# A change to a kernel

A Trainium2 kernel in raw Bass. Each change is traced through the code before it is run; then its result is given, and at the end why.

## The inputs

From the reference program:

~~~python
D_MODEL = 1024
BATCH = 1
SEQ = 256
DEPTH = 2
ATTN_HEAD_DIM = 64
ATTN_HEADS = D_MODEL // 256
ATTN_V_DIM = 2 * ATTN_HEAD_DIM
ATTN_QK_WIDTH = ATTN_HEADS * 2 * ATTN_HEAD_DIM
ATTN_V_WIDTH = ATTN_HEADS * ATTN_V_DIM
Q_BLOCK = 128
ROPE_THETA = 10000.0
SSM_GROUP_CH = 16
SSM_GROUPS = D_MODEL // 32
SSM_WIDTH = SSM_GROUPS * SSM_GROUP_CH
SSM_STATE = 64
SSM_DT_MIN = 1e-3
SSM_DT_MAX = 1e-1
N_BRANCHES = 2
OFF_K = ATTN_QK_WIDTH
OFF_V = OFF_K + ATTN_QK_WIDTH
OFF_U = OFF_V + ATTN_V_WIDTH
OFF_G = OFF_U + SSM_WIDTH
IN_WIDTH = OFF_G + N_BRANCHES * D_MODEL
D_FF = 256 * ((8 * D_MODEL // 3 + 255) // 256)
N_EXPERTS = 8
TOP_K = 2
MOE_BLOCK = 256
RMS_EPS = 1e-6
kernel_name = "hybrid_diffattn_s5_moe_encoder"
_drawn_inputs = setup_inputs
def setup_inputs(seed: int = 0) -> dict:
    key = jax.random.key(seed)
    ks = iter(jax.random.split(key, 40))
    f32 = jnp.float32
    n_dense = (DEPTH + 1) // 2
    n_moe = DEPTH // 2
    def nrm(shape, scale):
        return jax.random.normal(next(ks), shape, f32) * scale
    def gain(shape):
        return 1.0 + nrm(shape, 0.02)
    ssm_p = (DEPTH, 2, SSM_GROUPS, SSM_STATE)
    n_idx = jnp.arange(SSM_STATE, dtype=f32)
    return {
        "x": nrm((BATCH, SEQ, D_MODEL), 1.0),
        "norm_mix": gain((DEPTH, D_MODEL)),
        "w_in": nrm((DEPTH, D_MODEL, IN_WIDTH), D_MODEL ** -0.5),
        "attn_lambda": nrm((DEPTH, 4, ATTN_HEAD_DIM), 0.1),
        "attn_subln": gain((DEPTH, ATTN_V_DIM)),
        "ssm_lam_re": -0.5 + nrm(ssm_p, 0.01),
        "ssm_lam_im": math.pi * n_idx + nrm(ssm_p, 0.01),
        "ssm_log_dt": jax.random.uniform(next(ks), (DEPTH, 2, SSM_GROUPS), f32,
                                         math.log(SSM_DT_MIN), math.log(SSM_DT_MAX)),
        "ssm_b_re": nrm((DEPTH, 2, SSM_GROUPS, SSM_STATE, SSM_GROUP_CH), (2 * SSM_GROUP_CH) ** -0.5),
        "ssm_b_im": nrm((DEPTH, 2, SSM_GROUPS, SSM_STATE, SSM_GROUP_CH), (2 * SSM_GROUP_CH) ** -0.5),
        "ssm_c_re": nrm((DEPTH, 2, SSM_GROUPS, SSM_GROUP_CH, SSM_STATE), (2 * SSM_STATE) ** -0.5),
        "ssm_c_im": nrm((DEPTH, 2, SSM_GROUPS, SSM_GROUP_CH, SSM_STATE), (2 * SSM_STATE) ** -0.5),
        "ssm_d": nrm((DEPTH, SSM_WIDTH), 1.0),
        "w_glu": nrm((DEPTH, SSM_WIDTH, SSM_WIDTH), SSM_WIDTH ** -0.5),
        "w_branch": nrm((DEPTH, N_BRANCHES, ATTN_V_WIDTH, D_MODEL), ATTN_V_WIDTH ** -0.5),
        "w_out": nrm((DEPTH, D_MODEL, D_MODEL), D_MODEL ** -0.5),
        "norm_ffn": gain((DEPTH, D_MODEL)),
        "ffn_w1": nrm((n_dense, D_MODEL, D_FF), D_MODEL ** -0.5),
        "ffn_w3": nrm((n_dense, D_MODEL, D_FF), D_MODEL ** -0.5),
        "ffn_w2": nrm((n_dense, D_FF, D_MODEL), D_FF ** -0.5),
        "moe_router": nrm((n_moe, D_MODEL, N_EXPERTS), D_MODEL ** -0.5),
        "moe_w1": nrm((n_moe, N_EXPERTS, D_MODEL, D_FF), D_MODEL ** -0.5),
        "moe_w3": nrm((n_moe, N_EXPERTS, D_MODEL, D_FF), D_MODEL ** -0.5),
        "moe_w2": nrm((n_moe, N_EXPERTS, D_FF, D_MODEL), D_FF ** -0.5),
        "norm_final": gain((D_MODEL,)),
    }
def setup_inputs(seed=0):
    import zlib
    import numpy as np
    out = dict(_drawn_inputs(seed))
    spreads = {}
    factors = {}
    for name, (base, spread) in spreads.items():
        noise = np.random.default_rng([zlib.crc32(name.encode()), seed]).standard_normal(out[name].shape)
        drawn = base * np.exp(spread * noise) if base else spread * noise
        out[name] = __import__('jax').numpy.asarray(drawn.astype(out[name].dtype))
    for name, factor in factors.items():
        out[name] = (out[name] * factor).astype(out[name].dtype)
    return out
~~~

## The kernel

This version passes the check below. Parts that the changes do not touch are left out, as marked.

~~~python
import math
import concourse.bass as bass
from concourse import mybir
from contextlib import ExitStack
P = 128
SEQ, D = 256, 1024
TH = SEQ // P
KD = D // P
HEADS, HD = 4, 64
WA = HEADS * 2 * HD
NGATE = 2
IN_WIDTH = 4 * WA + NGATE * D
D_FF = 2816
# ... lines 14 to 18 left out
TW = 2048
RAWS, SPLITS = 11, 3
FC = 256
NCH = D_FF // FC
MIX_TILES, FFN_TILES = 25, 3 * NCH
T_FFN0 = MIX_TILES
T_MIX1 = T_FFN0 + FFN_TILES
# ... lines 26 to 70 left out
class Order:
    def __init__(self, eng, sem):
        self.eng, self.sem, self.n, self.turn, self.per = eng, sem, 0, None, 0
    def step(self, ins):
        ins.then_inc(self.sem, 1)
        self.n += 1
        self.eng.wait_ge(self.sem, self.n if self.turn is None else self.turn * self.per + self.n)
# ... lines 78 to 84 left out
def build(nc, x, norm_mix, w_in, attn_lambda, attn_subln, ssm_lam_re, ssm_lam_im, ssm_log_dt, ssm_b_re, ssm_b_im,
# ... lines 86 to 89 left out
    MUL, ADD, SUB = ALU.mult, ALU.add, ALU.subtract
    ctx = ExitStack()
    with ctx:
        def sb(name, shape, dt=f32):
            return ctx.enter_context(nc.sbuf_tensor(name, shape, dt))
        def sem(name):
            return ctx.enter_context(nc.semaphore(name))
        raw = sb("raw", [P, RAWS, TW])
        hi = sb("hi", [P, SPLITS, TW], f32r)
        lo = sb("lo", [P, SPLITS, TW], f32r)
        at_hi = sb("at_hi", [P, KD, SEQ], f32r)
        at_lo = sb("at_lo", [P, KD, SEQ], f32r)
        ht_hi = sb("ht_hi", [P, 2, SEQ], f32r)
        ht_lo = sb("ht_lo", [P, 2, SEQ], f32r)
# ... lines 104 to 116 left out
        sum_ready, y_half, xn_scaled, whole_inv = sem("sum_ready"), sem("y_half"), sem("xn_scaled"), sem("whole_inv")
# ... lines 118 to 168 left out
        banks = [ctx.enter_context(nc.psum_tensor(f"bank{i}", [P, 512], f32)) for i in range(8)]
        PJ, PY, PV, TR = banks[0:2], banks[2:4], banks[4:6], banks[6:8]
        raw_full = [sem(f"raw_full{i}") for i in range(RAWS)]
        hi_ready, lo_ready, tile_used = sem("hi_ready"), sem("lo_ready"), sem("tile_used")
# ... lines 173 to 179 left out
        tr_full = sem("tr_full")
        tr_free = [sem("tr_free0"), sem("tr_free1")]
        at_hi_ready, at_lo_ready = sem("at_hi_ready"), sem("at_lo_ready")
# ... lines 183 to 200 left out
        h_full, g_ready, h_done, ht_tr, ht_hi_ready, ht_lo_ready = (sem("h_full"), sem("g_ready"), sem("h_done"), sem("ht_tr"),
                                                                    sem("ht_hi_ready"), sem("ht_lo_ready"))
# ... lines 203 to 228 left out
        def moe_full_value(j, turn):
            s = moe_slot(j)
            base = raw_uses(s, T_MOE) if s < 3 else 0
            first = min(i for i in range(FFN_TILES) if moe_slot(i) == s)
# ... lines 233 to 289 left out
        cols = piece(256, 48).rearrange("p (a t e) -> p a t e", a=2, t=2)
# ... lines 291 to 392 left out
        def _(sp):
# ... lines 394 to 397 left out
            def load(slot, parts):
                for dst, src in parts:
                    sp.dma_start(dst, src).then_inc(raw_full[slot], 16)
            def split_k(slot, w, k0, c0, n):
                kk = TW // n
                dst = raw[:, slot, :].rearrange("p (k c) -> p k c", c=n)
                src = w[k0 * P:(k0 + kk) * P, c0:c0 + n].rearrange("(k p) c -> p k c", p=P)
                return [(dst[:, h * kk // 2:(h + 1) * kk // 2, :], src[:, h * kk // 2:(h + 1) * kk // 2, :]) for h in range(2)]
            def ffn_parts(slot, kind, c, w1, w3, w2):
# ... lines 407 to 409 left out
                dst = raw[:, slot, :].rearrange("p (k w c) -> p k w c", w=2, c=FC)
# ... lines 411 to 413 left out
            def static_tile(t, parts):
                slot = raw_slot(t)
                if t >= 3:
                    sp.wait_ge(lo_ready, t - 2)
                load(slot, parts(slot))
            def expert_tile(j, here, after):
# ... lines 420 to 423 left out
                if kind[0] == "k":
                    k0 = 0 if kind == "ka" else KD // 2
                    dst = raw[:, s, :].rearrange("p (k w c) -> p k w c", w=2, c=FC)
# ... lines 427 to 467 left out
            with sp.Fori(0, NCH - 1) as c:
                for i, (kind, ahead) in enumerate((("a", 1), ("b", 1), ("c", 0))):
                    slot = raw_slot(T_FFN0 + 2 + i)
                    sp.wait_ge(lo_ready, 3 * c + (T_FFN0 + 2 + i - 2))
                    if kind == "c":
                        dst = raw[:, slot, :].rearrange("p (f c) -> p f c", c=D)
                        for f in range(2):
                            sp.dma_start(dst[:, f, :], f2[bass.ds(c * FC + f * P, P), :]).then_inc(raw_full[slot], 16)
                    else:
                        k0 = 0 if kind == "a" else 4
                        dst = raw[:, slot, :].rearrange("p (k w c) -> p k w c", w=2, c=FC)
                        for j, w in enumerate((f1, f3)):
                            src = w[k0 * P:(k0 + 4) * P, bass.ds(c * FC + FC, FC)].rearrange("(k p) c -> p k c", p=P)
                            sp.dma_start(dst[:, :, j, :], src).then_inc(raw_full[slot], 16)
            static_tile(T_MIX1 - 1, lambda s: ffn_parts(s, "c", NCH - 1, f1, f3, f2))
            mixer(1)
            def expert(turn, here, after):
                for j in range(AHEAD, FFN_TILES + AHEAD):
# ... lines 486 to 490 left out
                    sp.wait_ge(lo_ready, turn * FFN_TILES + (T_MOE + j - RAWS + 1))
# ... lines 492 to 502 left out
            with sp.If(last > NE - 1):
                with sp.Fori(NE - 1, last) as b:
# ... lines 505 to 514 left out
        def _(pe):
            def mm(o, a, b, start, stop):
                return pe.matmul(o, a, b, start=start, stop=stop)
            def three(o, a_hi, a_lo, b_hi, b_lo, start, stop):
                mm(o, a_hi, b_hi, start, False)
                mm(o, a_hi, b_lo, False, False)
                return mm(o, a_lo, b_hi, False, stop)
            def open_turn(name):
# ... lines 523 to 525 left out
                return TR[n % 2]
# ... lines 527 to 532 left out
            def proj(t, l, i, k0, first, last, between=None, rows=None):
                pe.wait_ge(lo_ready, t + 1)
                s = t % SPLITS
                for th in range(TH):
                    if rows is not None:
                        pe.wait_ge(at_lo_ready, at_count(l, rows[0], 2 * th + rows[1]))
                    if first and i == PJ_PER_LAYER - 1:
                        pe.wait_ge(x_added, 8 * l + th + 1)
                    elif first and i > 0:
                        pe.wait_ge(pj_free[th], pj_read(l, i - 1))
                    for k in range(4):
                        m = three(PJ[th][:, :], at_hi[:, k0 + k, th * P:(th + 1) * P], at_lo[:, k0 + k, th * P:(th + 1) * P],
                                  hi[:, s, k * 512:(k + 1) * 512], lo[:, s, k * 512:(k + 1) * 512],
                                  first and k == 0, last and k == 3)
                    if last and th == 0:
                        m.then_inc(pj0_full, 1)
                    if between is not None and th == 0:
                        between()
                m.then_inc(tile_used, 1)
            def norm_t(l, kind, n):
                for th in range(TH):
                    pe.wait_ge(xn_ready, 8 * l + (0 if kind == "x" else 4) + 2 * n + th + 1)
                    transposes((l, kind, 2 * th + n), [xn[:, th, (4 * n + i) * P:(4 * n + i + 1) * P] for i in range(4)])
# ... lines 556 to 639 left out
            def scores(l, j, c):
                h, th = j // 2, j % 2
                bank = TR[TURN[(l, "sc", j)] % 2]
# ... lines 643 to 646 left out
                mm(bank[:, c * SEQ:(c + 1) * SEQ], q_t[c * HD:(c + 1) * HD, h, th * P:(th + 1) * P],
# ... lines 648 to 654 left out
            def head_out(l, j):
                bank, h = TR[TURN[(l, "o", j)] % 2], j // 2
                pe.wait_ge(wt_ready, 8 * l + j + 1)
                for i in range(2):
                    m = mm(bank[:, 2 * P:3 * P], wdiff_t[:, i, :], vreg[:, i, h * P:(h + 1) * P], i == 0, i == 1)
# ... lines 660 to 666 stand in the diff
                if l == 0:
                    pe.wait_ge(dve_par, 1)
                    transposes("par", [row(PACK + i) for i in range(7)])
                if l == 0:
                    raw_matrices()
# ... lines 672 to 715 left out
                for s in range(8):
# ... lines 717 to 725 left out
                    elif s < 7:
# ... lines 727 to 764 left out
                norm_t(l, "h", 0)
# ... lines 766 to 772 left out
            def up2(c, a_tile, a_slot, b_tile, b_slot):
                pe.wait_ge(lo_ready, a_tile + 1)
                if c is not None:
                    pe.wait_ge(h_done, c)
                else:
                    pe.wait_ge(at_lo_ready, at_count(0, "h", 2))
                for th in range(TH):
                    if c is None:
                        if th == 1:
                            norm_t(0, "h", 1)
                        pe.wait_ge(x_added, 3 + th)
                    for k in range(4):
                        m = three(PJ[th][:, :], at_hi[:, k, th * P:(th + 1) * P], at_lo[:, k, th * P:(th + 1) * P],
                                  hi[:, a_slot, k * 512:(k + 1) * 512], lo[:, a_slot, k * 512:(k + 1) * 512], k == 0, False)
                m.then_inc(tile_used, 1)
                if c is not None:
                    hidden_t2(c)
                else:
                    pe.wait_ge(at_lo_ready, at_count(0, "h", 3))
                pe.wait_ge(lo_ready, b_tile + 1)
                for th in range(TH):
                    for k in range(4):
                        m = three(PJ[th][:, :], at_hi[:, 4 + k, th * P:(th + 1) * P], at_lo[:, 4 + k, th * P:(th + 1) * P],
                                  hi[:, b_slot, k * 512:(k + 1) * 512], lo[:, b_slot, k * 512:(k + 1) * 512], False, k == 3)
                    if th == 0:
                        m.then_inc(h_full, 1)
                m.then_inc(tile_used, 1)
            def hidden_t2(done):
                pe.wait_ge(h_done, done)
                for th in range(TH):
                    for f in range(2):
# ... lines 804 to 810 stand in the diff
                    for th in range(TH):
                        for f in range(2):
# ... lines 813 to 830 stand in the diff
                    for k in range(4 * half, 4 * half + 4):
                        for i, a in enumerate((at_hi, at_lo)):
                            m = mm(PY[0][:, th * 16:(th + 1) * 16], a[:, k, th * P:(th + 1) * P], router_parts[:, k, :],
                                   k + th + i == 0, th + i == 2 and k == KD - 1)
                return m
            pe.wait_ge(at_lo_ready, at_count(1, "h", 2))
            pe.wait_ge(router_ready, 1)
            logits(0)
            norm_t(1, "h", 1)
# ... lines 840 to 850 left out
            def gather():
                for k in range(KD):
                    for th in range(TH):
                        m = mm(banks[4 + k // 4][:, (k % 4) * P:(k % 4 + 1) * P], xn[:, th, k * P:(k + 1) * P],
# ... lines 855 to 857 left out
            def slot_rows(b):
                pe.wait_ge(place_ready, b + 2)
                pe.wait_ge(gt_ready, b + 1)
                for th in range(TH):
                    m = mm(TR[1][:, 0:1], place[:, th, :], cst[:, C_ROW + th:C_ROW + th + 1], th == 0, th == 1)
                m.then_inc(slot_full, 1)
            def rows_t(b):
                pe.wait_ge(xg_in, b * 16 + 16)
                for k in range(KD):
                    m = pe.transpose(banks[4 + k // 4][:, (k % 4) * P:(k % 4 + 1) * P], xg[:, k * P:(k + 1) * P], ident)
                    if k % 4 == 3:
                        m.then_inc(xe_full, 1)
            def up(b, at, bank, half):
                s = (T_MOE + at) % SPLITS
                pe.wait_ge(lo_ready, b * FFN_TILES + (T_MOE + at + 1))
                for k in range(4):
                    m = three(bank[:, :], at_hi[:, 4 * half + k, 0:P], at_lo[:, 4 * half + k, 0:P],
                              hi[:, s, k * 512:(k + 1) * 512], lo[:, s, k * 512:(k + 1) * 512],
                              half == 0 and k == 0, half == 1 and k == 3)
                m.then_inc(tile_used, 1)
            def hidden_t(b, c):
                pe.wait_ge(h_done, b * NEC + (2 * NCH + c + 1))
                for f in range(h_width(c) // P):
                    m = pe.transpose(TR[0][:, f * P:(f + 1) * P], v_flat[:, f * P:(f + 1) * P], ident)
                m.then_inc(ht_tr, 1)
            def down(b, c, at, kind):
                s = (T_MOE + at) % SPLITS
                pe.wait_ge(lo_ready, b * FFN_TILES + (T_MOE + at + 1))
                pe.wait_ge(ht_lo_ready, b * NEC + (NCH + c + 1))
# ... lines 887 to 889 left out
                for f in range(2):
                    for n in range(2):
                        m = three(banks[2 + n][:, :], ht_rows_hi[:, f0 + f, :], ht_rows_lo[:, f0 + f, :],
                                  hi[:, s, f * D + n * 512:f * D + (n + 1) * 512],
                                  lo[:, s, f * D + n * 512:f * D + (n + 1) * 512],
                                  c % NEC == 0 and f0 + f == 0, c == NEC - 1 and f == 1)
                m.then_inc(tile_used, 1)
            def last_down(b):
                s = (T_MOE + FFN_TILES - 1) % SPLITS
                pe.wait_ge(lo_ready, b * FFN_TILES + (T_MOE + FFN_TILES))
                pe.wait_ge(ht_lo_ready, b * NEC + (NCH + NEC))
                for n in range(2):
                    for f in range(2):
                        m = three(banks[2 + n][:, :], ht_rows_hi[:, f, :], ht_rows_lo[:, f, :],
                                  hi[:, s, f * D + n * 512:f * D + (n + 1) * 512],
                                  lo[:, s, f * D + n * 512:f * D + (n + 1) * 512], False, f == 1)
                    m.then_inc(tail_half, 1)
            def last_combine(b):
                pe.wait_ge(gt_ready, b + 1)
                for n in range(2):
                    pe.wait_ge(tail_lo, n + 1)
                    for th in range(TH):
                        bank = comb_banks[2 * n + th]
                        mm(bank[:, :], gate_t[:, th, :], at_hi[:, 4 * n:4 * n + 4, P:2 * P], True, False)
                        mm(bank[:, :], gate_t[:, th, :], at_lo[:, 4 * n:4 * n + 4, P:2 * P], False, True).then_inc(tail_comb, 1)
            def place_numbers(b):
                for th in range(TH):
                    m = mm(TR[1][:, 0:3], place[:, th, :], numbers[:, :, th], th == 0, th == 1)
                m.then_inc(pg_full, 1)
            def place_t(b):
                for th in range(TH):
                    pe.transpose(TR[1][:, th * P:(th + 1) * P], place[:, th, :], ident)
                for th in range(TH):
                    m = mm(TR[1][:, TH * P:TH * P + 1], place[:, th, :], column[:, 1, th:th + 1], th == 0, th == 1)
                m.then_inc(pg_full, 1)
            def expert_step(b, c, final=False):
                for n, (kind, chunk) in enumerate(STEPS[c % NEC]):
# ... lines 927 to 929 left out
                    elif kind[:2] == "w2":
                        down(b, c, at, kind)
                    elif not (final and chunk == NEC):
                        if kind in ("w1a", "ka"):
                            if c == NEC - 1:
                                pe.wait_ge(h_done, b * NEC + (2 * NCH + c + 1))
                                pe.wait_ge(xe_lo_ready, 2 * b + 3)
                            else:
                                pe.wait_ge(g_ready, b * NEC + (2 * NCH + c + 1))
# ... lines 939 to 961 left out
            with pe.Fori(0, last) as b:
# ... lines 963 to 968 left out
        def _(act):
            own = Order(act, act_own)
            def split(t, full_sem, full, src, slot, after=True):
                act.wait_ge(full_sem, full)
                if after:
                    act.wait_ge(tile_used, t - (SPLITS - 1))
                act.activation(hi[:, slot, :], src, ACT.Copy).then_inc(hi_ready, 1)
            def split_moe(b, j):
                slot = moe_slot(j)
                split(b * FFN_TILES + (T_MOE + j), raw_full[slot], moe_full_value(j, b), raw[:, slot, :], (T_MOE + j) % SPLITS)
            def split_static(t):
                s = raw_slot(t)
                split(t, raw_full[s], 32 * (raw_uses(s, t) + 1), raw[:, s, :], t % SPLITS, t >= SPLITS)
            def at_part(l, kind, g, k0, kn, c0, scale=1.0):
                bank = wait_turn(act, (l, kind, g))
                act.activation(at_hi[:, k0:k0 + kn, c0:c0 + P], bank[:, 0:kn * P].rearrange("p (k c) -> p k c", k=kn),
# ... lines 985 to 1000 left out
            def evac(name, dst, bank_cols=512):
                bank = wait_turn(act, name)
                act.activation(dst, bank[:, 0:bank_cols], ACT.Copy).then_inc(tr_free[TURN[name] % 2], 1)
            def from_pj(l, i, tile, dst, func, scale=1.0, view=None):
                for th in range(TH):
                    if th == 0:
                        act.wait_ge(pj0_full, use(l, i) + 1)
                    else:
                        act.wait_ge(tile_used, tile + 1)
                    src = PJ[th][:, :] if view is None else view(PJ[th][:, :])
                    factor = scale(th) if callable(scale) else scale
                    act.activation(dst(th), src, func, scale=factor).then_inc(pj_free[th], 1)
# ... lines 1013 to 1018 left out
            def scale_second(l, j):
                act.wait_ge(factor_ready, 8 * l + j + 1)
                act.activation(second, TR[TURN[(l, "sc", j)] % 2][:, SEQ:2 * SEQ], ACT.Copy, scale=col(C1)).then_inc(second_scaled, 1)
# ... lines 1022 to 1034 left out
            def quarters(l, kind, n, scale=1.0):
                for th in range(TH):
                    at_part(l, kind, 2 * th + n, 4 * n, 4, th * P, scale)
# ... lines 1038 to 1069 left out
            def mixer(l):
                t = T_MIX[l]
                if l > 0:
                    quarters(l, "x", 0)
                    squares(0, 4)
                    squares(1, 6)
                else:
                    quarters(l, "x", 0)
# ... lines 1078 to 1090 left out
                quarters(l, "x", 1)
# ... lines 1092 to 1141 left out
                for th in range(TH):
                    act.wait_ge(chan_full, 2 * l + th + 1)
                    act.activation(at_hi[:, 4:8, th * P:(th + 1) * P], PV[th][:, :].rearrange("p (k s) -> p k s", k=4),
# ... lines 1145 to 1162 left out
                quarters(l, "m", 0, 0.5)
                split_static(t + 22)
                quarters(l, "m", 1, 0.5)
# ... lines 1166 to 1173 left out
                def ahead(i):
                    if l == 0:
                        split_static(t + 25 + i)
                    else:
                        split_moe(0, i)
                ahead(0)
                quarters(l, "h", 0)
                ahead(1)
                if l == 1:
# ... lines 1183 to 1188 stand in the diff
            def evac_heads(l, kind, th, dst):
                bank = wait_turn(act, (l, kind, th))
                act.activation(dst[:, :, th * P:(th + 1) * P], bank[:, :].rearrange("p (h s) -> p h s", h=HEADS), ACT.Copy,
                               scale=-(HD ** -0.5) if kind == "q" else 1.0).then_inc(tr_free[TURN[(l, kind, th)] % 2], 1)
            act.wait_ge(row_zero, 1)
# ... lines 1194 to 1197 left out
            act.wait_ge(rows_in, 48)
            act.activation(row(R_EDT)[:, 0:2], row(R_DT)[:, 0:2], ACT.Exp).then_inc(act_par, 1)
            mixer(0)
            def silu2(full0, used1):
                for th in range(TH):
# ... lines 1203 to 1230 stand in the diff
            act.activation(r_exp, r_diff, ACT.Exp).then_inc(gate_exp, 1)
            def gathered(n):
                for g in range(2):
                    act.wait_ge(xe_full, 2 * n + (g - 1))
                    act.activation(at_hi[:, 4 * g:4 * g + 4, 0:P], banks[4 + g][:, :].rearrange("p (k c) -> p k c", k=4),
                                   ACT.Copy).then_inc(xe_hi_ready, 1)
            def silu(b, c):
                act.wait_ge(tile_used, b * FFN_TILES + (T_MOE + gate_last(c) + 1))
                act.activation(v_flat[:, 0:h_width(c)], PJ[0][:, 0:h_width(c)], ACT.Silu).then_inc(g_ready, 1)
            def hidden_hi_of(b, c):
                act.wait_ge(ht_tr, b * NEC + (NCH + c + 1))
                act.activation(ht_rows_hi[:, 0:h_width(c) // P, :], TR[0][:, 0:h_width(c)].rearrange("p (f s) -> p f s", s=P),
                               ACT.Copy).then_inc(ht_hi_ready, 1)
            def result(b, used):
                act.wait_ge(tile_used, used)
# ... lines 1246 to 1252 left out
            def expert_step(b, c, final=False):
# ... lines 1254 to 1256 left out
                if c == 2 and final:
                    act.wait_ge(pg_full, b + 1)
                    act.activation(gate_t, TR[1][:, 0:SEQ].rearrange("p (t c) -> p t c", t=TH), ACT.Copy)
                    act.activation(place_gate, TR[1][:, SEQ:SEQ + 1], ACT.Copy).then_inc(gt_ready, 1)
# ... lines 1261 to 1280 left out
            with act.Fori(0, last) as b:
# ... lines 1282 to 1286 left out
            for n in range(2):
                act.wait_ge(tail_half, n + 1)
                act.activation(at_hi[:, 4 * n:4 * n + 4, P:2 * P], PY[n][:, :].rearrange("p (k c) -> p k c", k=4),
                               ACT.Copy, scale=place_gate).then_inc(tail_hi, 1)
            for n in range(2):
                for th in range(TH):
# ... lines 1293 to 1296 left out
                    if n == 1:
                        own.step(m)
                        act.wait_ge(var_ready, 5)
                        act.activation(col(RT + th), col(SS2 + th), ACT.Sqrt, bias=col(VAR + th),
                                       scale=1.0 / D).then_inc(tail_root, 1)
                if n == 0:
                    own.step(m)
                    act.activation(col(VAR, 2), col(SS, 2), ACT.Copy, scale=1.0 / D, bias=EPS).then_inc(var_ready, 1)
# ... lines 1305 to 1309 left out
        def _(dve):
            own = Order(dve, dve_own)
            tt, ts, stt = dve.tensor_tensor, dve.tensor_scalar, dve.scalar_tensor_tensor
            def split(t, slot, src):
                dve.wait_ge(hi_ready, t + 1)
                tt(lo[:, slot, :], src, hi[:, slot, :].bitcast(f32), SUB).then_inc(lo_ready, 1)
            def split_moe(b, j):
                split(b * FFN_TILES + (T_MOE + j), (T_MOE + j) % SPLITS, raw[:, moe_slot(j), :])
            def split_static(t):
                split(t, t % SPLITS, raw[:, raw_slot(t), :])
            def at_part(l, kind, g, k0, kn, c0, scale=None):
                bank = TR[TURN[(l, kind, g)] % 2]
                dve.wait_ge(at_hi_ready, at_count(l, kind, g))
                src = bank[:, 0:kn * P].rearrange("p (k c) -> p k c", k=kn)
                dst, first = at_lo[:, k0:k0 + kn, c0:c0 + P], at_hi[:, k0:k0 + kn, c0:c0 + P].bitcast(f32)
                if scale is None:
                    tt(dst, src, first, SUB).then_inc(at_lo_ready, 1)
                else:
                    stt(dst, src, scale, first, MUL, SUB).then_inc(at_lo_ready, 1)
# ... lines 1329 to 1335 left out
            def inverses(stage):
# ... lines 1337 to 1339 left out
                ts(col(VAR, 2), col(SS, 2), 1.0 / D, EPS, MUL, ADD).then_inc(var_ready, 1)
# ... lines 1341 to 1344 left out
            def quarters(l, kind, n, scale=None):
                for th in range(TH):
                    at_part(l, kind, 2 * th + n, 4 * n, 4, th * P, scale)
            def rotary(l, name, dst):
                i = place_of(l, name)
                cos_t, sin_t = (cst[:, c:c + 128].rearrange("p (t c) -> p t c", t=2) for c in (C_COS, C_SIN))
                for th in range(TH):
                    if th == 0:
                        dve.wait_ge(pj0_full, use(l, i) + 1)
                    else:
                        dve.wait_ge(tile_used, T_MIX[l] + 2 * i + 2)
# ... lines 1356 to 1364 left out
                    tt(dst[:, th, :], a_flat[:, 0:512], a_flat[:, 512:1024], ADD).then_inc(rot_ready, 1)
                    dve.wait_ge(rot_ready, 4 * l + (0 if name == "q" else 2) + th + 1)
            def rotated(l, m):
# ... lines 1368 to 1378 left out
                own.step(tt(v[:, 1, :], v[:, 1, :], rot2[:, 1, :], SUB))
# ... lines 1380 to 1388 left out
            def next_factor(k):
# ... lines 1390 to 1394 left out
                tt(coef[:, k, 0], coef_tmp[0][:, 0], coef_tmp[1][:, 0], SUB)
                own.step(tt(coef[:, k, 1], coef_tmp[0][:, 1], coef_tmp[1][:, 1], ADD))
            def input_power(dst, k):
# ... lines 1398 to 1408 left out
                for q0, q1, aps in dst:
                    tt(aps[0], t1[:, 0, q0:q1], whole_bank(PV[0])[:, q0:q1], SUB)
# ... lines 1411 to 1429 left out
            def weights(l, j):
# ... lines 1431 to 1433 left out
                stt(wdiff, TR[TURN[(l, "sc", j)] % 2][:, 0:SEQ], col(RR), second, MUL, ADD).then_inc(w_ready, 1)
            def gated(l, i, tile, g, n):
                for th in range(TH):
                    if th == 0:
                        dve.wait_ge(pj0_full, use(l, i) + 1)
                    else:
                        dve.wait_ge(tile_used, tile + 1)
# ... lines 1441 to 1446 left out
            def add_out(l, i, tile, n):
                for th in range(TH):
                    if th == 0:
                        dve.wait_ge(pj0_full, use(l, i) + 1)
                    else:
                        dve.wait_ge(tile_used, tile + 1)
                    z = xres[:, th, n * 512:(n + 1) * 512]
                    tt(z, z, PJ[th][:, :], ADD).then_inc(x_added, 1)
                    dve.wait_ge(x_added, 8 * l + 2 * n + th + 1)
                    gained(2 * l + 1, n, th)
            def mixer(l):
                t = T_MIX[l]
# ... lines 1459 to 1467 stand in the diff
                if l == 0:
                    for k in range(4):
                        next_factor(k)
                    dve.wait_ge(braw_full, 1)
                    input_power(whole(bbar), 0)
# ... lines 1473 to 1503 left out
                if l == 0:
                    dve.wait_ge(lam_exp, 1)
                    le = col(LEXP, 4).rearrange("p (l a) -> p l a", l=2)
                    own.step(tt(col(NLAM, 2), le[:, :, 1], le[:, :, 0], SUB))
# ... lines 1508 to 1521 left out
                for h in range(TH):
                    half = slice(h * P, (h + 1) * P)
                    dve.wait_ge(at_hi_ready, at_count(l, "sa", h))
                    tt(at_lo[:, 4:8, half], PV[h][:, :].rearrange("p (k s) -> p k s", k=4),
                       at_hi[:, 4:8, half].bitcast(f32), SUB).then_inc(at_lo_ready, 1)
# ... lines 1527 to 1552 left out
                quarters(l, "m", 0, 0.5)
                gated(l, 12, t + 20, 1, 1)
                split_static(t + 22)
                quarters(l, "m", 1, 0.5)
                split_static(t + 23)
                split_static(t + 24)
                add_out(l, 13, t + 22, 0)
                def ahead(i):
                    if l == 0:
                        split_static(t + 25 + i)
                    else:
# ... lines 1564 to 1578 stand in the diff
                gained(2, n, th)
            TWO_PI_A = 6.28125
            TWO_PI_B = round((2 * math.pi - TWO_PI_A) * 2 ** 20) / 2 ** 20
            TWO_PI_C = 2 * math.pi - TWO_PI_A - TWO_PI_B
            MAGIC = 1.5 * 2.0 ** 23
# ... lines 1584 to 1592 left out
            quarters(0, "x", 0)
# ... lines 1594 to 1604 left out
            quarters(0, "x", 1)
# ... lines 1606 to 1625 left out
            own.step(tt(row(R_t), row(R_t), row(R_u), SUB))
# ... lines 1627 to 1633 left out
                            bank[:, 0:448].rearrange("p (x d q) -> p x q d", d=2, q=PAIRS)).then_inc(tr_free[TURN["par"] % 2], 1)
            mixer(0)
            def hidden2(g, tr, first):
                for th in range(TH):
                    dve.wait_ge(g_ready, g + th)
                    if not first:
# ... lines 1640 to 1649 stand in the diff
            split_turn(0, t + 2)
            hidden2(1, 0, True)
            split_turn(1, t + 3)
            split_turn(2, t + 4)
            hidden_lo(1, SEQ)
            with dve.Fori(1, NCH - 1) as c:
                split_turn(0, c * 3 + (t + 2))
                hidden2(c * 2 + 1, c, False)
                split_turn(1, c * 3 + (t + 3))
                split_turn(2, c * 3 + (t + 4))
# ... lines 1660 to 1668 stand in the diff
            ts(numbers[:, 1, :], cst[:, C_ROW:C_ROW + TH], -1.0, float(SEQ), MUL, ADD)
            dve.memset(numbers[:, 2, :], 1.0)
            dve.wait_ge(logits_full, 1)
            bank = PY[0]
            sums = bank[:, 0:32].rearrange("p (t i e) -> p t i e", t=2, i=2)
            own.step(dve.tensor_copy(r_tmp, sums[:, :, 0, :]))
# ... lines 1675 to 1678 left out
            own.step(tt(r_diff, r_best[:, :, 1], r_best[:, :, 0], SUB))
# ... lines 1680 to 1685 left out
            own.step(dve.memset(cols, 0.0))
            own.step(dve.memset(cols[:, 0, :, :], -1000.0))
# ... lines 1688 to 1693 left out
            own.step(tt(cols[:, 1, :, 0:NE], r_hot[:, 0, :, :], r_hot[:, 1, :, :], ADD))
# ... lines 1695 to 1698 left out
            own.step(ts(cols[:, 0, :, 0:NE], r_pos, -1.0, None, ADD))
# ... lines 1700 to 1704 left out
            def gathered(n):
                for g in range(2):
                    dve.wait_ge(xe_hi_ready, 2 * n + (g - 1))
                    tt(at_lo[:, 4 * g:4 * g + 4, 0:P], banks[4 + g][:, :].rearrange("p (k c) -> p k c", k=4),
                       at_hi[:, 4 * g:4 * g + 4, 0:P].bitcast(f32), SUB).then_inc(xe_lo_ready, 1)
            own.step(dve.tensor_copy(column, cols[:, :, :, 0]))
# ... lines 1711 to 1714 left out
            ts(r_pos, cols[:, 0, :, 0:NE], 1000.0 - P, None, ADD)
# ... lines 1716 to 1718 left out
            for i, values in enumerate((r_pos, cols[:, 1, :, 0:NE])):
                own.step(tt(x_tmp, values.unsqueeze(2).broadcast_to([P, 2, 3, NE]),
                            x_one.unsqueeze(1).broadcast_to([P, 2, 3, NE]), MUL))
                own.step(dve.tensor_reduce(cols[:, i, :, NE:MAXB], x_tmp, AX.X, ADD))
            own.step(ts(cols[:, 0, :, NE:MAXB], cols[:, 0, :, NE:MAXB], -1000.0, None, ADD))
# ... lines 1724 to 1727 left out
            def hidden(b, c):
                dve.wait_ge(g_ready, b * NEC + (2 * NCH + c + 1))
                if h_width(c) == EC:
                    dve.wait_ge(tile_used, b * FFN_TILES + (T_MOE + up_last(c) + 1))
                right = PJ[1][:, 0:EC] if h_width(c) == EC else PJ[0][:, FC:2 * FC]
                tt(v_flat[:, 0:h_width(c)], v_flat[:, 0:h_width(c)], right, MUL).then_inc(h_done, 1)
            def hidden_lo_of(b, c):
                dve.wait_ge(ht_hi_ready, b * NEC + (NCH + c + 1))
                tt(ht_rows_lo[:, 0:h_width(c) // P, :], TR[0][:, 0:h_width(c)].rearrange("p (f s) -> p f s", s=P),
                   ht_rows_hi[:, 0:h_width(c) // P, :].bitcast(f32), SUB).then_inc(ht_lo_ready, 1)
            def numbers_of(b):
                dve.wait_ge(pg_full, b + 1)
                dve.wait_ge(y_out, b * 16 + Y_START)
                dve.tensor_copy(place_gate, TR[1][:, 0:1])
                own.step(stt(row_tmp, TR[1][:, 2:3], 0.0, cst[:, C_SLOT:C_SLOT + 1], ALU.is_equal, MUL))
                tt(token_row[:, :], TR[1][:, 1:2], row_tmp, ADD).then_inc(gt_ready, 1)
# ... lines 1744 to 1746 left out
            def expert_step(b, c, final=False):
# ... lines 1748 to 1756 left out
                if c == 2 and not final:
                    numbers_of(b)
                    own.step(dve.tensor_copy(column, cols[:, :, :, bass.ds(b + 1, 1)].rearrange("p a t o -> p a (t o)")))
                    places().then_inc(place_ready, 1)
                if c == 3 and not final:
                    dve.wait_ge(slot_full, b + 1)
                    ts(slot_row[:, :], TR[1][:, 0:1], -1.0, float(SEQ), MUL, ADD).then_inc(slot_ready, 1)
# ... lines 1764 to 1774 left out
            with dve.Fori(0, last) as b:
# ... lines 1776 to 1781 left out
            for n in range(2):
                dve.wait_ge(tail_hi, n + 1)
                stt(at_lo[:, 4 * n:4 * n + 4, P:2 * P], PY[n][:, :].rearrange("p (k c) -> p k c", k=4), place_gate,
                    at_hi[:, 4 * n:4 * n + 4, P:2 * P].bitcast(f32), MUL, SUB).then_inc(tail_lo, 1)
# ... lines 1786 to 1799 left out
        def _(pool):
# ... lines 1801 to 1838 left out
            def turn_forward(l, m):
# ... lines 1840 to 1850 left out
                for po, src, r in ((p1, z, 0), (p2, z[:, ::-1], 1)):
                    for d in range(2):
                        dst = po[:, :, :, 0, :] if d == 0 else po[:, :, :, 1, ::-1]
# ... lines 1854 to 1890 left out
            pool.dma_start(xn_rows[SEQ:SEQ + 1, :], zero_row).then_inc(rows_out, 16)
# ... lines 1892 to 1969 left out
~~~

## The check

Each version is built for the chip and then run in the instruction-level simulator with its race detector on. The run must end, and the outputs must be finite and agree with the reference within bounds. A version can fail by a data race, a semaphore race, a deadlock, NaN or inf, wrong values, a read of memory that it has not written, or a refusal by the build. The simulator fills memory that was never written with NaN and refuses most reads of bytes that still belong to an earlier tile. The race detector takes semaphore waits and drains, with what follows from them, as order. Queue order serves between TensorE's matmuls and transposes, except in the row-tile case below; on another engine it does not order a compute instruction's write after an earlier compute instruction's read, whatever the distance. It also counts as data races, when nothing orders them, two engines on one PSUM bank and 32-partition quadrant, reads included; two matmuls from different row tiles of one tiling mode into one bank and quadrant; and two Pool instructions in which different Q7 cores both read or both write the same 16 partitions, the cores being counted from each operand's start partition. A wait on an engine's compute instruction covers its earlier compute instructions. Most reads of SBUF or PSUM bytes last written under another tensor's name are refused, padding included.

## Change 1, to the kernel above

~~~diff
--- before.py
+++ after.py
@@ -660,7 +660,8 @@
                 m.then_inc(tr_full, 1)
             def mixer(l):
                 t = T_MIX[l]
-                norm_t(l, "x", 0)
+                if l == 0:
+                    norm_t(l, "x", 0)
                 proj(t, l, 0, 0, True, False, lambda: norm_t(l, "x", 1), rows=("x", 0))
                 pe.wait_ge(at_lo_ready, at_count(l, "x", 3))
                 proj(t + 1, l, 0, 4, False, True)
@@ -804,7 +805,7 @@
                         m = pe.transpose(TR[0][:, f * SEQ + th * P:f * SEQ + (th + 1) * P],
                                          v_flat[:, (2 + th) * FC + f * P:(2 + th) * FC + (f + 1) * P], ident)
                 m.then_inc(ht_tr, 1)
-            def down2(tile, slot, parts, start, stop):
+            def down2(tile, slot, parts, start, stop, between=None):
                 pe.wait_ge(lo_ready, tile + 1)
                 pe.wait_ge(ht_lo_ready, parts)
                 for n in range(2):
@@ -813,18 +814,35 @@
                             m = three(banks[2 + 2 * th + n][:, :], ht_hi[:, f, th * P:(th + 1) * P], ht_lo[:, f, th * P:(th + 1) * P],
                                       hi[:, slot, f * D + n * 512:f * D + (n + 1) * 512],
                                       lo[:, slot, f * D + n * 512:f * D + (n + 1) * 512], start and f == 0, stop and f == 1)
-                    if stop and n == 0:
-                        m.then_inc(y_half, 1)
+                    if between is not None and n == 0:
+                        between()
+                m.then_inc(tile_used, 1)
+            def last_down2(tile):
+                pe.wait_ge(lo_ready, tile + 1)
+                pe.wait_ge(ht_lo_ready, NCH)
+                slot = tile % 3
+                for n in range(2):
+                    for th in range(TH):
+                        for f in range(2):
+                            m = three(banks[2 + 2 * th + n][:, :], at_hi[:, 4 + f, th * P:(th + 1) * P], at_lo[:, 4 + f, th * P:(th + 1) * P],
+                                      hi[:, slot, f * D + n * 512:f * D + (n + 1) * 512],
+                                      lo[:, slot, f * D + n * 512:f * D + (n + 1) * 512], False, f == 1)
+                        if n == 0:
+                            m.then_inc(y_half, 1)
+                        elif th == 0:
+                            norm_t(1, "x", 0)
                 m.then_inc(tile_used, 1)
             t = T_FFN0
             up2(None, t, t % 3, t + 1, (t + 1) % 3)
             up2(2, t + 2, (t + 2) % 3, t + 3, t % 3)
             down2(t + 4, (t + 4) % 3, 1, True, False)
-            with pe.Fori(1, NCH - 1) as c:
+            with pe.Fori(1, NCH - 2) as c:
                 up2(c * 2 + 2, c * 3 + (t + 2), (t + 2) % 3, c * 3 + (t + 3), t % 3)
                 down2(c * 3 + (t + 4), (t + 4) % 3, c + 1, False, False)
-            hidden_t2(2 * NCH)
-            down2(T_MIX1 - 1, (T_MIX1 - 1) % 3, NCH, False, True)
+            c = NCH - 2
+            up2(c * 2 + 2, c * 3 + (t + 2), (t + 2) % 3, c * 3 + (t + 3), t % 3)
+            down2(c * 3 + (t + 4), (t + 4) % 3, c + 1, False, False, lambda: hidden_t2(2 * NCH))
+            last_down2(T_MIX1 - 1)
             mixer(1)
             def logits(half):
                 for th in range(TH):
@@ -1183,6 +1201,8 @@
                     act.wait_ge(router_in, 16)
                     act.activation(router_parts[:, :, 0:NE], router, ACT.Copy).then_inc(router_hi_ready, 1)
                 squares(1, 8 * l + 2)
+                if l == 0:
+                    split_static(T_FFN0 + 2)
                 quarters(l, "h", 1)
                 roots(2 * l + 1)
                 load_gain(norm_mix[1, :] if l == 0 else norm_final)
@@ -1203,28 +1223,30 @@
                     act.wait_ge(h_full if th == 0 else tile_used, full0 if th == 0 else used1)
                     act.activation(v_flat[:, th * FC:(th + 1) * FC], PJ[th][:, 0:FC], ACT.Silu,
                                    scale=inverse(th)).then_inc(g_ready, 1)
-            def hidden_hi(n, cols):
+            def hidden_hi(n, cols, dst=ht_hi[:, :, :]):
                 act.wait_ge(ht_tr, n)
-                act.activation(ht_hi[:, :, 0:cols], TR[0][:, 0:2 * cols].rearrange("p (f s) -> p f s", f=2),
+                act.activation(dst[:, :, 0:cols], TR[0][:, 0:2 * cols].rearrange("p (f s) -> p f s", f=2),
                                ACT.Copy).then_inc(ht_hi_ready, 1)
             t = T_FFN0
-            def ffn_turn(c, used):
+            def ffn_turn(c, used, first=False):
                 def split_turn(i):
                     s = raw_slot(t + 2 + i)
                     split(c * 3 + (t + 2 + i), raw_full[s], c * 32 + 32 * (raw_uses(s, t + 2 + i) + 1), raw[:, s, :], (t + 2 + i) % 3)
-                split_turn(0)
+                if not first:
+                    split_turn(0)
                 silu2(c + 1, used)
                 split_turn(1)
                 split_turn(2)
                 hidden_hi(c + 1, SEQ)
             act.wait_ge(inv_ready, 2)
-            ffn_turn(0, t + 2)
+            ffn_turn(0, t + 2, True)
             with act.Fori(1, NCH - 1) as c:
                 ffn_turn(c, c * 3 + (t + 1))
             silu2(NCH, t + 3 * (NCH - 1) + 1)
             split_static(T_MIX1 - 1)
+            act.wait_ge(tile_used, T_MIX1 - 2)
+            hidden_hi(NCH, SEQ, at_hi[:, 4:6, :])
             split_static(T_MIX1)
-            hidden_hi(NCH, SEQ)
             split_static(T_MIX1 + 1)
             mixer(1)
             act.wait_ge(sel_early, 1)
@@ -1459,9 +1481,10 @@
                 if l > 0:
                     for th in range(TH):
                         add_ffn(0, th)
+                    quarters(l, "x", 0)
                     add_ffn(1, 0)
-                    quarters(l, "x", 0)
                     add_ffn(1, 1)
+                    split_static(t + 1)
                     quarters(l, "x", 1)
                 split_static(t + 2)
                 inverses(2 * l)
@@ -1564,15 +1587,17 @@
                         split_moe(0, i)
                 ahead(0)
                 quarters(l, "h", 0)
-                ahead(1)
                 if l == 1:
+                    ahead(1)
                     dve.wait_ge(router_hi_ready, 1)
                     tt(router_parts[:, :, NE:2 * NE], router, router_parts[:, :, 0:NE].bitcast(f32), SUB).then_inc(router_ready, 1)
                 add_out(l, 14, t + 24, 1)
+                if l == 0:
+                    ahead(1)
                 quarters(l, "h", 1)
                 inverses(2 * l + 1)
             def add_ffn(n, th):
-                dve.wait_ge(y_half if n == 0 else tile_used, 1 if n == 0 else T_MIX1)
+                dve.wait_ge(y_half if n == 0 else tile_used, th + 1 if n == 0 else T_MIX1)
                 z = xres[:, th, n * 512:(n + 1) * 512]
                 tt(z, z, banks[2 + 2 * th + n][:, :], ADD).then_inc(x_added, 1)
                 dve.wait_ge(x_added, 4 + 2 * n + th + 1)
@@ -1640,10 +1665,10 @@
                         dve.wait_ge(ht_tr, tr)
                     stt(v_flat[:, (2 + th) * FC:(3 + th) * FC], v_flat[:, th * FC:(th + 1) * FC], col(RI + th),
                         PJ[th][:, FC:2 * FC], MUL, MUL).then_inc(h_done, 1)
-            def hidden_lo(n, cols):
+            def hidden_lo(n, cols, dst=ht_lo[:, :, :], first=ht_hi[:, :, :]):
                 dve.wait_ge(ht_hi_ready, n)
-                tt(ht_lo[:, :, 0:cols], TR[0][:, 0:2 * cols].rearrange("p (f s) -> p f s", f=2),
-                   ht_hi[:, :, 0:cols].bitcast(f32), SUB).then_inc(ht_lo_ready, 1)
+                tt(dst[:, :, 0:cols], TR[0][:, 0:2 * cols].rearrange("p (f s) -> p f s", f=2),
+                   first[:, :, 0:cols].bitcast(f32), SUB).then_inc(ht_lo_ready, 1)
             t = T_FFN0
             def split_turn(i, tile):
                 split(tile, (t + 2 + i) % 3, raw[:, raw_slot(t + 2 + i), :])
@@ -1660,9 +1685,8 @@
                 hidden_lo(c + 1, SEQ)
             hidden2(2 * NCH - 1, NCH - 1, False)
             split_static(T_MIX1 - 1)
+            hidden_lo(NCH, SEQ, at_lo[:, 4:6, :], at_hi[:, 4:6, :])
             split_static(T_MIX1)
-            hidden_lo(NCH, SEQ)
-            split_static(T_MIX1 + 1)
             mixer(1)
             for th in range(TH):
                 ts(xn[:, th, :], xn[:, th, :], col(RI + th), None, MUL).then_inc(xn_scaled, 1)
~~~

### Trace

1. Hunks in order.
- PE `mixer`: `norm_t(l, "x", 0)` is issued only for l == 0.
- PE `down2`: gains `between`, loses its `y_half` increment. New `last_down2` reads `at_hi`/`at_lo[:, 4:6]`, writes banks 2 to 5, increments `y_half` per th, and calls `norm_t(1, "x", 0)`.
- PE FFN loop: shortened by one trip; that trip is unrolled with `hidden_t2(2 * NCH)` in its `down2`.
- Act `mixer`: tile 27 is split inside layer 0. `hidden_hi` takes a destination, `ffn_turn` takes `first`, and the tail puts the last hidden chunk in `at_hi[:, 4:6, :]` before splitting tile 58.
- DVE `mixer`: `quarters(1, "x", 0)` goes before `add_ffn(1, 0)`; `split_static(t + 1)` moves in. For l == 0 `ahead(1)` follows `add_out(14)`. `add_ffn` waits `th + 1`. `hidden_lo` takes operands, and the tail is reordered.

2. Constants: NCH = 11, T_FFN0 = 25, FFN_TILES = 33, T_MIX1 = 58. `Fori(1, NCH - 1)` on DVE and Act must be c = 1..9 (turn 0 outside, chunk 10 after), so the end is exclusive. The PE loop now runs c = 1..8. First trip c = 1: up tiles 30 and 31, down tile 32. Middle c = 5: 42, 43, 44. Last c = 8: 51, 52, 53. Unrolled c = 9: 54 (slot 27%3 = 0, 54%3 = 0), 55 (slot 1), down 56 (slot 29%3 = 2, 56%3 = 2), with `ht_lo_ready` 10. Then `last_down2(57)`, slot 0. Every tile appears once, and `tile_used` reaches 58.

3. Can `hidden_t2(22)` inside `down2(56)` block? It waits `h_done` 22, from DVE `hidden2(21, 10, False)`, which needs `g_ready` 21 and 22 and `ht_tr` 10. Act's `silu2(11, 56)` needs `h_full` 11 and `tile_used` 56, both given by up2 of tiles 54/55, issued earlier on PE. Act's preceding `hidden_hi(10)` needs `ht_tr` 10, also earlier. Nothing needs the second half of tile 56, so there is no cycle. TR[0] is rewritten there: its former readers are `hidden_hi(10)` and `hidden_lo(10)`, both before `hidden2(21)` on DVE's chain (`ht_hi_ready` 10). `h_done` 22 covers them.

4. Is `at_hi[:, 4:6]` free when Act writes chunk 10? Its last reader is up2's second half on tile 55. The line `act.wait_ge(tile_used, T_MIX1 - 2)` is 56, which tile 55 posts. DVE's `at_lo[:, 4:6]` write follows `ht_hi_ready` 11, hence the same point. Meanwhile `down2(56)` continues reading `ht_hi`/`ht_lo`, which nobody overwrites. Types are f32r on both sides, the shape is [P, 2, 256], and the TR[0] view `f*SEQ + th*P` matches the read `at_hi[:, 4 + f, th * P:...]`. DVE has one PSUM input and one SBUF input, which is legal.

5. Does `last_down2` start with the right data? It waits `lo_ready` 58 (DVE split 57) and `ht_lo_ready` 11. Act split 57 needs `tile_used` 55, Act split 58 needs 56, Act split 59 needs 57, which is all of `down2(56)`. Each refers to the tile that held the slot three earlier. DVE does 57, `hidden_lo`, 58, then 59 in `mixer(1)`, so `lo_ready` still counts in tile order; `split_static(t + 2)` is 60 and comes after 59.

6. The wait in the middle of `last_down2` is a deadlock candidate. After n = 1, th = 0, `norm_t(1, "x", 0)` waits `xn_ready` 9 and 10. These follow from `add_ffn(0, 0)` and `add_ffn(0, 1)`, which now need `y_half` 1 and 2, posted after the n = 0 pairs of banks 2 and 4. DVE reaches them after split 58, which needs only `hi_ready` 59 (Act, `tile_used` 56). The body of `gained` is left out; its call sits in `add_ffn` and the printed part asks for no `tile_used` 58 there. DVE then sits in `quarters(1, "x", 0)` for `at_hi_ready`; Act has done 58 and 59 and enters `quarters(1, "x", 0)`, fed by these transposes. PE then finishes n = 1, th = 1 and posts 58, which `add_ffn(1, *)` awaits. The old position of `add_ffn(1, 0)` before `quarters` would have closed a cycle; the moved line avoids it.

7. PSUM banks in that overlap: index `2 + 2 * th + n`. DVE reads bank 2 while PE may write 4, then bank 4 while PE writes 3 and 5. `y_half` 1 covers bank 2, `y_half` 2 covers bank 4, and `tile_used` 58 covers 3 and 5. The transposes go to TR banks 6/7; the TR[0] readers of chunk 10 are finished by the `ht_lo_ready` 11 wait. `first_mm` bits of banks 2 to 5 are touched only by their own groups, since the Trainium skill's PSUM page makes the clear one bank's. The accumulation holds.

8. Does layer 1's normalised input overwrite the borrowed region early? Act `quarters(1, "x", 0)` writes k = 0..3, disjoint from 4:6, and tile 54's reads of those are past. `quarters(1, "x", 1)` writes 4:8 and needs the turn full from `norm_t(1, "x", 1)`, issued inside `proj(58)` after `last_down2`. A wait on PE's later transpose covers its earlier matmuls. DVE's `at_lo` write follows `at_hi_ready`. That line of waits is sufficient.

9. Layer 1 proceeds: `proj(58)` needs `lo_ready` 59, done before DVE's `mixer(1)`, and at-count of ("x", 0) and ("x", 2), from the moved `quarters`. Its `between` needs `xn_ready` 11 and 12 from `add_ffn(1, *)`. `proj(59)` needs `lo_ready` 60: DVE split 59 awaits `hi_ready` 60, which Act supplies before its mixer. PJ's last readers were covered by `h_done` 22.

10. Early split of tile 27 on Act: it waits `tile_used` 25 and raw tile 27. Tile 24's `proj` does not need Act's later `quarters(0, "h", 1)`, since `add_out(14)` itself consumes tile 24 by `tile_used` 25. SP loads tile 27 on `lo_ready` 25, from DVE split 24, which precedes `add_out(13)`. The full value `32 * (raw_uses + 1)` equals the old one at c = 0. hi slot 0 held tile 24, used by then. With `first` True, `ffn_turn(0)` does not split it twice.

11. DVE's `ahead(1)` (tile 26) after `add_out(14)`: `add_out(14)` needs tile 24 only, whose `lo_ready` is 25. PE first asks for 27 in up2's second half, after `norm_t(0, "h", 1)`, fed by `add_out(14)`. SP tile 29 then waits 27, merely later. The l == 1 order is unchanged.

12. Weighing: no printed wait is left without a source, and no count disagrees. The riskiest access is chunk 10 written into `at_hi[:, 4:6, :]`, closed by `act.wait_ge(tile_used, T_MIX1 - 2)` before it and the turn wait for `norm_t(1, "x", 1)` after it. The residual risk is in unseen lines such as `gained` and `open_turn`. The forecast is a pass.

Verdict before the run: it passes the check (chance of passing: 86 in 100).

### Result

The version passed the check. It also gave the right result on a Trainium2 chip.

## Why change 1 passed

A near version failed with a data race:

~~~text
RaceCondition: Single-core race (core 0)
WRITE(at_hi) without proper synchronization with prior op READ(at_hi) which is PE instruction #2253, but this WRITE is only synchronized with PE instructions through #2251.
Prior Instruction I-3331 :  PE Matmult out=[dt.float32@bank5_set:[[512, 128], [1, 512]]] in=[dt.float32r@lo_set+512:[[6144, 128], [1, 512]], dt.float32r@at_hi_set+128:[[2048, 128], [1, 128]]] start_tensor_calc=False stop_tensor_calc=False tile_size=(128, 128) tile_position=(0, 0) 
[cut]
~~~

From that version to this one:

~~~diff
--- before.py
+++ after.py
@@ -825,5 +825,5 @@
                     for th in range(TH):
                         for f in range(2):
-                            m = three(banks[2 + 2 * th + n][:, :], at_hi[:, f, th * P:(th + 1) * P], at_lo[:, f, th * P:(th + 1) * P],
+                            m = three(banks[2 + 2 * th + n][:, :], at_hi[:, 4 + f, th * P:(th + 1) * P], at_lo[:, 4 + f, th * P:(th + 1) * P],
                                       hi[:, slot, f * D + n * 512:f * D + (n + 1) * 512],
                                       lo[:, slot, f * D + n * 512:f * D + (n + 1) * 512], False, f == 1)
@@ -1246,5 +1246,5 @@
             split_static(T_MIX1 - 1)
             act.wait_ge(tile_used, T_MIX1 - 2)
-            hidden_hi(NCH, SEQ, at_hi[:, 0:2, :])
+            hidden_hi(NCH, SEQ, at_hi[:, 4:6, :])
             split_static(T_MIX1)
             split_static(T_MIX1 + 1)
@@ -1686,5 +1686,5 @@
             hidden2(2 * NCH - 1, NCH - 1, False)
             split_static(T_MIX1 - 1)
-            hidden_lo(NCH, SEQ, at_lo[:, 0:2, :], at_hi[:, 0:2, :])
+            hidden_lo(NCH, SEQ, at_lo[:, 4:6, :], at_hi[:, 4:6, :])
             split_static(T_MIX1)
             mixer(1)
~~~

The risky place is `last_down2(T_MIX1 - 1)`. It issues `norm_t(1, "x", 0)` after the n = 1, th = 0 matmuls, so the n = 1, th = 1 matmuls still read the last hidden chunk after those transposes.

`quarters(1, "x", 0)` on the activation engine waits only for the transposes, then writes `at_hi[:, 0:4]`. That wait covers earlier PE instructions only. The chunk sits in `at_hi[:, 4:6, :]`, so the writes miss it. `k = 4..7` is written by `quarters(1, "x", 1)`, whose transposes come from `proj`'s `between`, issued after `last_down2`.

The near version put the chunk in `at_hi[:, 0:2, :]`. Its message names a read with output `bank5` (2 + 2·1 + 1: n = 1, th = 1), `at_hi_set+128` (k = 0, th = 1) and `lo_set+512` (f = 0, n = 1). That is the second matmul of its `three`, PE #2253. The write was ordered only through #2251, likely the last transpose. The writer is cut; likely it is the th = 1 part of `quarters(1, "x", 0)`.

The rule comes from the check's text and the message: a wait on a compute instruction covers that engine's earlier compute instructions, not later ones.

The trace in hindsight. Step 8 decided it: the early writes are "k = 0..3, disjoint from 4:6", and `quarters(1, "x", 1)` follows transposes issued after `last_down2`. Step 6 is false in "The old position of `add_ffn(1, 0)` before `quarters` would have closed a cycle": its `tile_used` 58 follows transposes needing `xn_ready` 9 and 10, already supplied by `add_ffn(0, 0)` and `add_ffn(0, 1)`, and th = 1 matmuls with no wait. No printed wait there needs DVE's `quarters` (that order not run; `open_turn` is left out). Step 7 is false for bank 5 in "then bank 4 while PE writes 3 and 5": the bank 5 matmuls come after the transposes that wait for `xn_ready` 10, which follows the read of bank 4 in `add_ffn(0, 1)`; of these two only bank 3 can be written during that read, and the step's conclusion stands. The other counts hold on recount. Steps 6 and 12 rested on the unseen `gained` and `open_turn`; the pass settles that doubt for the simulator, the right chip result for that run.

To carry over. When transposes that release a writer on another engine are moved into the middle of a matmul group, check which matmuls come after them and that the released writes miss every slice those matmuls still read.
